# A change to a kernel

A Trainium2 kernel in Tile. Each change is traced through the code before it is run; then its result is given, and at the end why.

## The inputs

From the reference program:

~~~python
D_MODEL = 1024
BATCH = 1
SEQ = 256
DEPTH = 2
N_HEADS = 16
HEAD_DIM = D_MODEL // N_HEADS
ROPE_DIM = HEAD_DIM // 4
ROPE_THETA = 500000.0
ATTN_SCALE = HEAD_DIM ** -0.5
DILATED_PAIRS = ((128, 1), (512, 4), (2048, 16))
N_DIL = len(DILATED_PAIRS)
BAND_BLOCK = 128
MOBA_BLOCK = 256
MOBA_TOPK = 3
MOBA_QCHUNK = 128
D_FF = 2816
CONV_WIDTH = 3
RMS_EPS = 1e-6
N_LAYERS_A = (DEPTH + 1) // 2
N_LAYERS_B = DEPTH // 2
kernel_name = "hybrid_dilated_moba_convffn"
_drawn_inputs = setup_inputs
def setup_inputs(seed: int = 0) -> dict:
    key = jax.random.key(seed)
    ks = jax.random.split(key, 16)
    hd_all = N_HEADS * HEAD_DIM
    def w(k, shape, fan_in):
        return jax.random.normal(k, shape, jnp.float32) * fan_in ** -0.5
    def gain(k, shape):
        return 1.0 + 0.1 * jax.random.normal(k, shape, jnp.float32)
    return {
        'x': jax.random.normal(ks[0], (BATCH, SEQ, D_MODEL), jnp.float32),
        'attn_norm': gain(ks[1], (DEPTH, D_MODEL)),
        'a_w_qkv': w(ks[2], (N_LAYERS_A, D_MODEL, 3 * N_DIL * hd_all), D_MODEL),
        'a_q_norm': gain(ks[3], (N_LAYERS_A, N_DIL, HEAD_DIM)),
        'a_k_norm': gain(ks[4], (N_LAYERS_A, N_DIL, HEAD_DIM)),
        'a_w_o': w(ks[5], (N_LAYERS_A, hd_all, D_MODEL), hd_all),
        'b_w_qkv': w(ks[6], (N_LAYERS_B, D_MODEL, 3 * hd_all), D_MODEL),
        'b_q_norm': gain(ks[7], (N_LAYERS_B, HEAD_DIM)),
        'b_k_norm': gain(ks[8], (N_LAYERS_B, HEAD_DIM)),
        'b_w_o': w(ks[9], (N_LAYERS_B, hd_all, D_MODEL), hd_all),
        'ffn_norm': gain(ks[10], (DEPTH, D_MODEL)),
        'ffn_w_up': w(ks[11], (DEPTH, D_MODEL, 2 * D_FF), D_MODEL),
        'ffn_conv_w': w(ks[12], (DEPTH, CONV_WIDTH, 2 * D_FF), CONV_WIDTH),
        'ffn_conv_b': 0.01 * jax.random.normal(ks[13], (DEPTH, 2 * D_FF), jnp.float32),
        'ffn_w_down': w(ks[14], (DEPTH, D_FF, D_MODEL), D_FF),
    }
def setup_inputs(seed=0):
    import zlib
    import numpy as np
    out = dict(_drawn_inputs(seed))
    spreads = {}
    factors = {'a_q_norm': 2.836,
     'a_k_norm': 2.823,
     'b_q_norm': 3.488,
     'b_k_norm': 3.897,
     'ffn_conv_b': 5.261}
    for name, (base, spread) in spreads.items():
        noise = np.random.default_rng([zlib.crc32(name.encode()), seed]).standard_normal(out[name].shape)
        drawn = base * np.exp(spread * noise) if base else spread * noise
        out[name] = __import__('jax').numpy.asarray(drawn.astype(out[name].dtype))
    for name, factor in factors.items():
        out[name] = (out[name] * factor).astype(out[name].dtype)
    return out
~~~

## The kernel

This version passes the check below.

~~~python
from contextlib import ExitStack
import numpy as np
import concourse.bass as bass
import concourse.tile as tile
from concourse import mybir
from concourse.masks import make_identity
from concourse._compat import with_exitstack
F32 = mybir.dt.float32
F32R = mybir.dt.float32r
I32 = mybir.dt.int32
AF = mybir.ActivationFunctionType
ALU = mybir.AluOpType
AX = mybir.AxisListType
P = 128
D = 1024
S = 256
NH = 16
HD = 64
NG = 3
DFF = 2816
NFB = DFF // P
PK = 8 + 128 + 128 + 2 * 8 * NFB
EPS = 1e-6
HS = 4
SW = HS * HD
NSEC = NH // HS
NEG = -1.0e30
PAIRS = ((128, 1), (512, 4), (2048, 16))
RAW, WB, QB, TB, AHEAD = 4, 8, 5, 6, 5
FINE, WARM = 4, 9
PUMPS = (0, 0, 1, 2, 1, 1, 1, 0, 2, 1, 1)
OUT_UNITS = ((0, 0), (0, 1), (1, 0), (1, 1), (0, 2), (1, 2), (0, 3), (1, 3))
OUT_ORDER = (((1, 0, 0, 1), (1, 1, 0, 1), (2, 0, 2, 3), (0, 1, 2), (1, 0, 4, 5), (0, 0, 6), (0, 0, 7), (0, 1, 3), (1, 1, 4),
              (1, 1, 5), (0, 1, 6), (0, 1, 7)),
             tuple((1, 0, u) for u in range(8)) + tuple((int(u < 6), 1, u) for u in range(8)))
def r32(ap):
    return ap.bitcast(F32)
class Stream:
    def __init__(self, nc, pool, srcs):
        self.nc, self.pool, self.srcs = nc, pool, srcs
        self.raw, self.parts = [], []
        self.taken = self.free = self.done = 0
        self.gone = set()
    def load(self, n=RAW):
        while len(self.raw) < min(len(self.srcs), self.done + n):
            src = self.srcs[len(self.raw)]
            t = self.pool.tile(list(src.shape), F32, name="raw", bufs=RAW)
            if len(src.shape) > 3 and src.shape[2] > 1:
                for i in range(src.shape[1]):
                    self.nc.sync.dma_start(t[:, i], src[:, i])
            else:
                self.nc.sync.dma_start(t, src)
            self.raw.append(t)
    @staticmethod
    def pieces(i):
        return (slice(0, 1), slice(1, 2)) if i < FINE else (slice(None),)
    def start(self, n=1):
        for _ in range(n):
            if len(self.parts) < min(len(self.srcs), self.free + WB):
                raw = self.raw[len(self.parts)]
                hi = self.pool.tile(list(raw.shape), F32R, name="whi", bufs=WB)
                lo = self.pool.tile(list(raw.shape), F32R, name="wlo", bufs=WB)
                for i in self.pieces(len(self.parts)):
                    self.nc.scalar.activation(hi[:, i], raw[:, i], AF.Copy)
                self.parts.append((hi, lo))
    def finish(self, n=WB):
        while self.done < len(self.parts) and n > 0:
            n -= 1
            hi, lo = self.parts[self.done]
            for i in self.pieces(self.done):
                self.nc.vector.tensor_sub(lo[:, i], self.raw[self.done][:, i], r32(hi[:, i]))
            self.done += 1
            self.load()
    def pump(self, n=1):
        self.start(n)
        self.finish()
    def take(self, n):
        while len(self.parts) < self.taken + n:
            k = len(self.parts)
            self.pump()
            assert len(self.parts) > k
        self.taken += n
        return [(i, *self.parts[i]) for i in range(self.taken - n, self.taken)]
    def release(self, *units):
        self.gone.update(u[0] for u in units)
        while self.free in self.gone:
            self.free += 1
@with_exitstack
def trunk_kernel(ctx, tc, x, a_w_qkv, a_w_o, b_w_qkv, b_w_o, ffn_norm, ffn_w_up, ffn_w_down, gains, pack, mask_a, mask_b,
                 x_t, out):
    nc = tc.nc
    cp = ctx.enter_context(tc.tile_pool(name="cp", bufs=1))
    wp = ctx.enter_context(tc.tile_pool(name="wp", bufs=1))
    bp = ctx.enter_context(tc.tile_pool(name="bp", bufs=1))
    sp = ctx.enter_context(tc.tile_pool(name="sp", bufs=1))
    ps = ctx.enter_context(tc.tile_pool(name="ps", bufs=1, space=bass.MemoryType.PSUM))
    ctx.enter_context(tc.manual_schedule())
    def qkv_cols(w, k0, nk, c0, n, stride):
        row = w.shape[1]
        return bass.AP(tensor=w.tensor, offset=w.offset + k0 * P * row + c0,
                       ap=[[row, P], [P * row, nk], [stride, n], [1, SW]])
    def qkv_units(w, ng):
        h3 = ng * NH * HD
        for sec in range(NSEC):
            for g in range(ng):
                c0 = g * NH * HD + sec * SW
                yield from (qkv_cols(w, 2 * u, 2, c0, 2, h3) for u in range(4))
            c0 = 2 * h3 + sec * SW
            if ng == 3:
                yield from (qkv_cols(w, 2 * u, 2, c0, 2, NH * HD) for u in range(4))
                c0 += 2 * NH * HD
            yield from (qkv_cols(w, 4 * u, 4, c0, 1, SW) for u in range(2))
    def out_units(w):
        wv = w.rearrange("(k p) n -> p k n", p=P)
        for n, u in OUT_UNITS:
            yield wv[:, 2 * u:2 * u + 2, n * 512:(n + 1) * 512]
    NPAIR = NFB // 2
    NT = 3
    DOWNS = {f: (2 * f - 4, 2 * f - 3) for f in range(2, NPAIR - NT + 2)}
    def ffn_units(l):
        wu = ffn_w_up[l].rearrange("(k p) n -> p k n", p=P)
        wd = ffn_w_down[l].rearrange("(b p) n -> p b n", p=P)
        for f in range(NPAIR):
            for j in range(2):
                c0 = j * DFF + f * 2 * P
                yield from (wu[:, 4 * h:4 * h + 4, c0:c0 + 2 * P] for h in range(2))
            yield from (wd[:, b, :] for b in DOWNS.get(f, ()))
        for b in range(NFB - 2 * NT, NFB):
            yield wd[:, b, :]
    ws = Stream(nc, wp, [u for l, (q, ng, o) in enumerate(((a_w_qkv[0], NG, a_w_o[0]), (b_w_qkv[0], 1, b_w_o[0])))
                         for it in (qkv_units(q, ng), out_units(o), ffn_units(l)) for u in it])
    now = [0]
    first, pre, mid, post = {}, {}, {}, {}
    def at(table, dt, fn, *args):
        table.setdefault(now[0] + dt, []).append((fn, args))
    def turn(fn, pump=2):
        t = now[0]
        ws.start(min(pump, 1 if len(ws.parts) - ws.taken >= AHEAD else 2))
        for f, a in first.pop(t, ()):
            f(*a)
        ws.finish(1)
        for f, a in pre.pop(t, ()):
            f(*a)
        ws.finish()
        if fn is not None:
            fn()
        for f, a in post.pop(t, ()):
            f(*a)
        now[0] += 1
    xr = cp.tile([P, 2, D], F32, name="xr")
    def gain_row(l):
        g = cp.tile([P, D], F32, name="gain", bufs=1)
        nc.gpsimd.dma_start(g, ffn_norm[l:l + 1, :].to_broadcast([P, D]))
        return g
    def load_T(c, h):
        nc.sync.dma_start(x_T[c][:, h * 512:(h + 1) * 512], x_t[:, c, h * 512:(h + 1) * 512])
    gn = cp.tile([P, 2, 8], F32, name="gn")
    nc.sync.dma_start(gn, gains.rearrange("p (l k) -> p l k", l=2))
    x_T = [xr[:, c, :] for c in range(2)]
    load_T(0, 0)
    ident = cp.tile([P, P], F32, name="ident")
    make_identity(nc, ident)
    ones = cp.tile([P, 1], F32, name="ones")
    nc.gpsimd.memset(ones, 1.0)
    mhalf = cp.tile([P, 2 * HS], F32, name="mhalf")
    nc.gpsimd.memset(mhalf, -0.5)
    ws.load(2)
    load_T(1, 0)
    load_T(0, 1)
    ws.load(3)
    load_T(1, 1)
    ws.load(4)
    pk = cp.tile([P, PK], F32, name="pk")
    nc.sync.dma_start(pk, pack)
    mA = cp.tile([P, 768], F32, name="mA")
    mB = cp.tile([P, 384], F32, name="mB")
    gcol = pk[:, 0:8].rearrange("p (j g) -> p j g", j=2)
    tabs = [pk[:, 8 + 64 * l:72 + 64 * l].rearrange("p (c j d) -> p c j d", c=2, j=2) for l in range(2)]
    gbf = pk[:, 136:264].rearrange("p (m d) -> p m d", d=16)
    cwT = [pk[:, 264 + l * 176:440 + l * 176] for l in range(2)]
    CG = cp.tile([P, 2, 4, 2, 16], F32, name="CG")
    SG = cp.tile([P, 2, 4, 2, 16], F32, name="SG")
    gqk = cp.tile([P, 4], F32, name="gqk")
    def gain_tables():
        for tab, m0, m1 in ((tabs[0], 0, 6), (tabs[1], 6, 8)):
            for c in range(2):
                n = m1 - m0
                g = gbf[:, m0:m1]
                o = CG[:, c].rearrange("p g j d -> p (g j) d")[:, m0:m1]
                nc.gpsimd.tensor_mul(o, tab[:, c, 0:1, :].to_broadcast([P, n, 16]), g)
                o = SG[:, c].rearrange("p g j d -> p (g j) d")[:, m0:m1]
                nc.gpsimd.tensor_mul(o[:, :, 0:8], tab[:, c, 1:2, 0:8].to_broadcast([P, n, 8]), g[:, :, 8:16])
                nc.gpsimd.tensor_mul(o[:, :, 8:16], tab[:, c, 1:2, 8:16].to_broadcast([P, n, 8]), g[:, :, 0:8])
        nc.gpsimd.tensor_mul(gqk, gcol[:, 0, :], gcol[:, 1, :])
        nc.gpsimd.tensor_scalar(gqk, gqk, HD ** -0.5, None, op0=ALU.mult)
        nc.gpsimd.memset(gqk[0:16, :], HD ** -0.5)
        nc.gpsimd.memset(gqk[64:80, :], HD ** -0.5)
    def rsqrt_pool(ssq, scale, eps, keep=None):
        n = ssq.shape[-1]
        v = sp.tile([P, 2 * HS], F32, name="rs_v", bufs=2)[:, 0:n]
        nc.gpsimd.tensor_scalar(v, ssq, scale, eps, op0=ALU.mult, op1=ALU.add)
        y = sp.tile([P, 2 * HS], F32, name="rs_y", bufs=4)[:, 0:n] if keep is None else keep
        nc.gpsimd.tensor_tensor(y, v, mhalf[:, 0:n], op=ALU.pow)
        return y
    class Norm:
        def __init__(self, dst, c):
            self.dst, self.c = dst, c
            self.acc = sp.tile([P, 2], F32, name="nacc", bufs=2)
        def square(self, h):
            junk = sp.tile([P, 512], F32, name="sq", bufs=2)
            nc.scalar.activation(junk, xr[:, self.c, h * 512:(h + 1) * 512], AF.Square,
                                 accum_out=self.acc[:, h:h + 1])
        def flip(self, src, name="acc", bufs=3):
            t = ps.tile([P, 512], F32, name=name, bufs=bufs)
            for k in range(4):
                nc.tensor.transpose(t[:, k * P:(k + 1) * P], src[:, k * P:(k + 1) * P], ident)
            return t
    class FullNorm(Norm):
        def __init__(self, dst, c, gain):
            super().__init__(dst, c)
            self.gain = gain
        def scale(self):
            ssq = sp.tile([P, 1], F32, name="rn_s", bufs=4)
            nc.gpsimd.tensor_add(ssq, self.acc[:, 0:1], self.acc[:, 1:2])
            r = rsqrt_pool(ssq, 1.0 / D, EPS, sp.tile([P, 1], F32, name="rn_r", bufs=4))
            self.xn = []
            for h in range(2):
                xn = bp.tile([P, 512], F32, name="qk", bufs=4)
                sl = slice(h * 512, (h + 1) * 512)
                nc.vector.scalar_tensor_tensor(xn, xr[:, self.c, sl], r, self.gain[:, sl], op0=ALU.mult, op1=ALU.mult)
                self.xn.append(xn)
        def transpose(self, h):
            split_T(self.dst, h * 4, 4, self.c, self.flip(self.xn[h]))
    class LateNorm(Norm):
        def __init__(self, dst, c, gain):
            super().__init__(dst, c)
            self.gain = gain
        def scale(self):
            self.ssq = sp.tile([P, 1], F32, name="rn_s", bufs=4)
            nc.gpsimd.tensor_add(self.ssq, self.acc[:, 0:1], self.acc[:, 1:2])
            self.offset()
            self.factor()
        def offset(self):
            self.eps = sp.tile([P, 1], F32, name="rn_e", bufs=4)
            nc.gpsimd.tensor_scalar(self.eps, self.ssq, EPS / D, EPS * EPS, op0=ALU.mult, op1=ALU.add)
        def factor(self):
            self.r = rsqrt_pool(self.ssq, 1.0 / D, EPS, sp.tile([P, 1], F32, name="rn_r", bufs=4))
        def transpose(self, h):
            xg = bp.tile([P, 512], F32, name="qk", bufs=4)
            t = self.flip(xr[:, self.c, h * 512:(h + 1) * 512], ("S", "PT")[self.c], 2)
            g = self.gain[:, h * 4:h * 4 + 4, None].to_broadcast([P, 4, P])
            nc.vector.tensor_mul(xg.rearrange("p (k t) -> p k t", t=P), t.rearrange("p (k t) -> p k t", t=P), g)
            split_T(self.dst, h * 4, 4, self.c, xg)
    class FirstNorm(LateNorm):
        def __init__(self, dst, c, gain, src, ssq):
            self.dst, self.c, self.gain = dst, c, gain
            self.src, self.ssq, self.sq = src, ssq, []
        def split(self, k0, nk):
            cs = slice(self.c * P, (self.c + 1) * P)
            ks = [(self.dst[:, k, 0, cs], self.dst[:, k, 1, cs], self.src[:, k * P:(k + 1) * P], self.gain[:, k:k + 1])
                  for k in range(k0, k0 + nk)]
            for hi, lo, src, g in ks:
                nc.scalar.activation(hi, src, AF.Copy, scale=g)
            for hi, lo, src, g in ks:
                nc.vector.scalar_tensor_tensor(lo, src, g, r32(hi), op0=ALU.mult, op1=ALU.subtract)
        def square(self, h):
            sq = bp.tile([P, 512], F32, name="qk", bufs=4)
            nc.scalar.activation(sq, self.src[:, h * 512:(h + 1) * 512], AF.Square)
            self.sq.append(sq)
            if h == 1:
                (nc.gpsimd, nc.vector)[self.c].tensor_add(self.sq[0], *self.sq)
        def sums(self):
            acc = ps.tile([P, 512], F32, name="S", bufs=2)[:, 0:1]
            for k in range(4):
                nc.tensor.matmul(acc, self.sq[0][:, k * P:(k + 1) * P], ones, start=(k == 0), stop=(k == 3))
            nc.scalar.activation(self.ssq, acc, AF.Copy)
            self.offset()
    def split_T(dst, k0, nk, c, src_ps, spread=False):
        if spread:
            d = dst[:, k0:k0 + nk].rearrange("p k j (i a c) -> p j c k a i", a=2, c=2)[:, :, c]
            hi, lo = d[:, 0], d[:, 1]
            s = src_ps[:, 0:nk * P].rearrange("p (k a i) -> p k a i", a=2, i=64)
        else:
            cs = slice(c * P, (c + 1) * P)
            hi, lo = dst[:, k0:k0 + nk, 0, cs], dst[:, k0:k0 + nk, 1, cs]
            s = src_ps[:, 0:nk * P].rearrange("p (k t) -> p k t", t=P)
        nc.scalar.activation(hi, s, AF.Copy)
        nc.vector.tensor_sub(lo, s, r32(hi))
    def new_T():
        return cp.tile([P, 8, 2, S], F32R, name="xT", bufs=2)
    def new_acc():
        return ps.tile([P, 512], F32, name="acc", bufs=3)
    def mm3(acc, T, k, c, hi, lo, first, last):
        cs = slice(c * P, (c + 1) * P)
        nc.tensor.matmul(acc, T[:, k, 0, cs], hi, start=first, stop=False)
        nc.tensor.matmul(acc, T[:, k, 1, cs], hi, start=False, stop=False)
        nc.tensor.matmul(acc, T[:, k, 0, cs], lo, start=False, stop=last)
    def attention(xT, norms, ng, g0, mask):
        dil = ng == 3
        moff = 3 * P if dil else P
        aT = new_T()
        def product(n, done):
            nk = 4 // n
            nu = 8 // nk
            box = {}
            def part(c, u):
                def go():
                    if c == 0:
                        box[u] = ws.take(2)
                    if u == 0:
                        box["acc", c] = new_acc()
                    for i, (_, hi, lo) in enumerate(box[u]):
                        if i == 1:
                            for f, a in mid.pop(now[0], ()):
                                f(*a)
                        for kk in range(nk):
                            k = (u + i) * nk + kk
                            mm3(box["acc", c][:, 0:n * SW], xT, k, c, hi[:, kk].rearrange("p j n -> p (j n)"),
                                lo[:, kk].rearrange("p j n -> p (j n)"), k == 0, k == 7)
                    if c == 1:
                        ws.release(*box[u])
                    if u + 2 == nu:
                        done(c, box["acc", c])
                return go
            for c in range(2):
                for u in range(0, nu, 2):
                    yield part(c, u)
        def qk_block(g, res, rq):
            res.append(None)
            def done(c, acc):
                qk = bp.tile([P, 512], F32, name="qk", bufs=4)
                sq = sp.tile([P, 512], F32, name="sq", bufs=2)
                nc.scalar.activation(sq, acc, AF.Square)
                nc.scalar.activation(qk, acc, AF.Copy)
                at(first, 1, head_sums, c, qk, sq)
            def head_sums(c, qk, sq):
                ssq = sp.tile([P, 8], F32, name="qssq", bufs=2)
                nc.vector.tensor_reduce(ssq, sq.rearrange("p (h d) -> p h d", d=HD), axis=AX.X, op=ALU.add)
                rs = rsqrt_pool(ssq, 1.0 / HD, norms[c].eps)
                t4 = qk.rearrange("p (j h d) -> p j h d", j=2, d=HD)
                ra = sp.tile([P, 2, HS, 16], F32, name="ra", bufs=1)
                rb = sp.tile([P, 2, HS, 16], F32, name="rb", bufs=1)
                cg = CG[:, c, g0 + g]
                sg = SG[:, c, g0 + g]
                nc.vector.tensor_mul(ra, t4[:, :, :, 0:16], cg[:, :, None, :].to_broadcast([P, 2, HS, 16]))
                for lo_, hi_ in ((0, 8), (8, 0)):
                    nc.vector.tensor_mul(rb[:, :, :, lo_:lo_ + 8], t4[:, :, :, hi_:hi_ + 8],
                                         sg[:, :, None, lo_:lo_ + 8].to_broadcast([P, 2, HS, 8]))
                nc.vector.tensor_add(t4[:, :, :, 0:16], ra, rb)
                at(first, 1, factors, c, qk, rs)
            def factors(c, qk, rs):
                h0 = 0 if dil else HS
                if not dil:
                    rq[c] = rs
                t3 = qk.rearrange("p (h d) -> p h d", d=HD)[:, h0:]
                nc.vector.tensor_mul(t3, t3, rs[:, h0:, None].to_broadcast([P, 8 - h0, HD]))
                at(post, 1, transpose, c, qk)
            def transpose(c, qk):
                if c == 0:
                    if dil and g > 0:
                        res[g] = [bp.tile([P, 2, 2, P], F32R, name="t0", bufs=TB) for _ in range(2)]
                    elif dil:
                        res[g] = [*(bp.tile([P, 2, 2, S], F32R, name="kT", bufs=QB) for _ in range(2)),
                                  bp.tile([P, 2, S], F32R, name="kL", bufs=2)]
                    else:
                        res[g] = (bp.tile([P, 2, 2, P], F32R, name="t0", bufs=TB),
                                  bp.tile([P, 2, 2, P], F32R, name="t0", bufs=TB),
                                  bp.tile([P, 2, 2, S], F32R, name="kT", bufs=QB))
                tp = new_acc()
                for i in range(4):
                    nc.tensor.transpose(tp[:, i * P:(i + 1) * P], qk[:, i * P:(i + 1) * P], ident)
                q = tp[:, 0:2 * P].rearrange("p (r t) -> p r t", r=2)
                k = tp[:, 2 * P:4 * P].rearrange("p (r t) -> p r t", r=2)
                gk = gqk[:, g0 + g:g0 + g + 1]
                cs = slice(c * P, (c + 1) * P)
                copies, subs = [], []
                def plain(t0):
                    copies.extend(((r32(t0[:, 0]), q, 1.0), (r32(t0[:, 1]), k, gk)))
                def split(hi, lo, src, scale):
                    copies.append((hi, src, 1.0 if scale is None else scale))
                    subs.append((hi, lo, src, scale))
                if dil and g > 0:
                    plain(res[g][c])
                elif dil:
                    qT, kT, kL = res[g]
                    for e in range(2):
                        r, o = slice(e * HD, e * HD + HD), slice(HD - e * HD, P - e * HD)
                        copies.append((kT[r, e, :, cs], k[r], gk[r]))
                        copies.append((qT[r, e, :, cs], q[r], 1.0))
                        subs.append((kT[r, e, :, cs], kL[r, :, cs], k[r], gk[r]))
                        subs.append((qT[r, e, :, cs], qT[o, e, :, cs], q[r], None))
                        at(post, 4 + e, nc.gpsimd.tensor_copy, kT[o, e, :, cs], kT[r, e, :, cs])
                else:
                    t0, q1, kT = res[g]
                    split(kT[:, :, 0, cs], kT[:, :, 1, cs], k, gk)
                    if c == 0:
                        plain(t0)
                    else:
                        split(q1[:, 0], q1[:, 1], q, None)
                for o, src, scale in copies:
                    nc.scalar.activation(o, src, AF.Copy, scale=scale)
                at(first, 1, second_parts, subs)
            def second_parts(subs):
                for hi, lo, src, scale in subs:
                    if scale is None:
                        nc.vector.tensor_sub(lo, src, r32(hi))
                    else:
                        nc.vector.scalar_tensor_tensor(lo, src, scale, r32(hi), op0=ALU.mult, op1=ALU.subtract)
            yield from product(2, done)
        def v_block(n, res):
            def done(c, acc):
                rt = norms[c].r
                if n == 2 or not dil:
                    res[c] = [bp.tile([P, SW], F32, name="v1", bufs=4)]
                    nc.scalar.activation(res[c][0], acc[:, 0:SW], AF.Copy, scale=rt)
                if n == 2:
                    t = bp.tile([P, 2, SW], F32, name="v2", bufs=3)
                    res[c].append(t)
                    for a in range(2):
                        r = slice(a * 64, (a + 1) * 64)
                        nc.scalar.activation(t[r, a], acc[r, SW:2 * SW], AF.Copy, scale=rt[r])
                elif dil:
                    t = res[c][1]
                    for a in range(2):
                        r = slice(a * 64, (a + 1) * 64)
                        nc.scalar.activation(t[64 - a * 64:128 - a * 64, a], acc[r, 0:SW], AF.Copy, scale=rt[r])
            yield from product(n, done)
        O = {}
        def step_A(sec, c, heads, qkT, v, rq):
            S2 = [ps.tile([P, 512], F32, name="S", bufs=2) for _ in range(2)]
            n = 3 * P if dil else (c + 1) * P
            cs = slice(c * P, (c + 1) * P)
            for i in range(0, len(heads), 2):
                two = [(S2[h % 2], i // 2 * n, slice(h % 2 * HD, h % 2 * HD + HD), h // 2) for h in heads[i:i + 2]]
                if not dil and c == 0:
                    t0 = qkT[0][0]
                    for s2, o, rows, pr in two:
                        nc.tensor.matmul(s2[:, o:o + n], r32(t0[rows, 0, pr]), r32(t0[rows, 1, pr]),
                                         start=True, stop=True)
                    continue
                if dil:
                    qT, kT, kL = qkT[0]
                    for e, (s2, o, rows, pr) in enumerate(two):
                        nc.tensor.matmul(s2[:, o:o + S], qT[:, e, pr, cs], kT[:, e, pr], start=True, stop=False)
                    for e, (s2, o, rows, pr) in enumerate(two):
                        nc.tensor.matmul(s2[:, o:o + S], qT[rows, e, pr, cs], kL[rows, pr], start=False, stop=True)
                else:
                    for a, b in ((0, 0), (1, 0), (0, 1)):
                        for s2, o, rows, pr in two:
                            nc.tensor.matmul(s2[:, o:o + S], qkT[0][1][rows, a, pr], qkT[0][2][rows, pr, b],
                                             start=(a + b == 0), stop=(b == 1))
                if dil:
                    for a in range(2):
                        r = slice(a * 64, (a + 1) * 64)
                        for j in range(2):
                            t = qkT[1 + (a + j) % 2][c]
                            for s2, o, rows, pr in two:
                                oj = o + S + j * 64
                                nc.tensor.matmul(s2[r, oj:oj + 64], r32(t[rows, 0, pr, r]), r32(t[rows, 1, pr, r]),
                                                 start=True, stop=True)
            at(first, 1, step_E, sec, c, heads, v, rq, S2, n)
        def step_E(sec, c, heads, v, rq, S2, n):
            den = sp.tile([P, 4], F32, name="den", bufs=2)
            sm = bp.tile([P, 768], F32, name="sm", bufs=2)
            mx = sp.tile([P, 4], F32, name="mx", bufs=2)
            nb_ = sp.tile([P, 4], F32, name="nbias", bufs=2)
            m = len(heads)
            for i, h in enumerate(heads):
                o = i // 2 * n
                nc.vector.tensor_tensor_reduce(
                    out=sm[:, i * n:(i + 1) * n], in0=S2[h % 2][:, o:o + n], in1=mask[:, c * moff:c * moff + n],
                    op0=ALU.add, op1=ALU.max, scale=1.0, scalar=-3.0e38, accum_out=mx[:, i:i + 1])
            if dil:
                nc.vector.tensor_scalar_mul(nb_[:, 0:m], mx[:, 0:m], -1.0)
            else:
                f = rq[c][:, heads[0]:heads[0] + m]
                nc.vector.scalar_tensor_tensor(nb_[:, 0:m], mx[:, 0:m], -1.0, f, op0=ALU.mult, op1=ALU.mult)
            for i, h in enumerate(heads):
                sl = slice(i * n, (i + 1) * n)
                nc.scalar.activation(sm[:, sl], sm[:, sl], AF.Exp, bias=nb_[:, i:i + 1],
                                     scale=1.0 if dil else rq[c][:, h:h + 1], accum_out=den[:, i:i + 1])
            at(first, 1, step_R, heads, sm, den, n)
            at(post, 1 if dil or sec < NSEC - 1 else 2, step_T, sec, c, heads, v, sm, n)
        def step_R(heads, sm, den, n):
            rd = sp.tile([P, 4], F32, name="rd", bufs=2)
            nc.vector.reciprocal(rd[:, 0:len(heads)], den[:, 0:len(heads)])
            for i in range(len(heads)):
                sl = slice(i * n, (i + 1) * n)
                nc.vector.tensor_scalar(sm[:, sl], sm[:, sl], rd[:, i:i + 1], None, op0=ALU.mult)
        def step_T(sec, c, heads, v, sm, n):
            tot = n * len(heads)
            Tp = [ps.tile([P, 512], F32, name="PT", bufs=2) for _ in range((tot + 511) // 512)]
            for b in range(tot // P):
                o = b % 4 * P
                nc.tensor.transpose(Tp[b // 4][:, o:o + P], sm[:, b * P:(b + 1) * P], ident)
            at(pre, 1, step_V, sec, c, heads, v, Tp, tot)
        def step_V(sec, c, heads, v, Tp, tot):
            pT = bp.tile([P, 768], F32, name="pT", bufs=2)
            for i, t in enumerate(Tp):
                w = min(512, tot - i * 512)
                nc.scalar.activation(pT[:, i * 512:i * 512 + w], t[:, 0:w], AF.Copy)
            at(post, 1, step_C, sec, c, heads, v, pT)
        def step_C(sec, c, heads, v, pT):
            if heads[0] == 0:
                O[sec, c] = ps.tile([P, 512], F32, name="O", bufs=1)
            nblk = 3 if dil else c + 1
            for i in range(0, len(heads), 2):
                blocks = [(b, slice(0, P), v[b][0]) for b in range(2 if dil else nblk)]
                if dil:
                    blocks[1:1] = [(2, slice(a * 64, a * 64 + 64), v[c][1][:, a]) for a in range(2)]
                for n, (b, q, vb) in enumerate(blocks):
                    for j, h in enumerate(heads[i:i + 2]):
                        o, p = h // 2 * P, ((i + j) * nblk + b) * P
                        nc.tensor.matmul(O[sec, c][j * HD:(j + 1) * HD, o + q.start:o + q.stop],
                                         vb[:, h * HD:(h + 1) * HD], pT[:, p + q.start:p + q.stop],
                                         start=(n == 0), stop=(n == len(blocks) - 1))
            if heads[-1] == HS - 1:
                at(first, 1, split_T, aT, sec * 2, 2, c, O[sec, c], dil)
        if dil:
            plan = [(13, 0, (0, 1)), (17, 0, (2, 3)), (22, 1, (0, 1)), (26, 1, (2, 3))]
            last = [(13, 0, (0, 1)), (14, 0, (2, 3)), (15, 1, (0, 1)), (16, 1, (2, 3))]
        else:
            plan = [(5, 0, (0, 1, 2, 3)), (7, 1, (0, 1)), (9, 1, (2, 3))]
            last = [(5, 0, (0, 1, 2, 3)), (9, 1, (0, 1)), (11, 1, (2, 3))]
        pumps = PUMPS if dil else (2, 0, 0, 2, 1, 2)
        for sec in range(NSEC):
            qk, v, rq = [], [None, None], {}
            for s, c, heads in (plan if sec < NSEC - 1 else last):
                at(post, s + (1 if sec == 0 and ng == 1 and c == 1 else 0), step_A, sec, c, heads, qk, v, rq)
            gens = [qk_block(g, qk, rq) for g in range(ng)] + ([v_block(2, v)] if ng == 3 else []) + [v_block(1, v)]
            fns = [fn for gen in gens for fn in gen]
            if sec == 0:
                fns[0:5] = [fns[i] for i in ((0, 2, 1, 3, 4) if dil else (0, 1, 4, 2, 3))]
            for i, fn in enumerate(fns):
                turn(fn, pumps[i] if sec == 0 and i < len(pumps) else 2)
        return aT
    def out_proj(l, aT, dst):
        gain = gain_row(l)
        acc, units = {}, {}
        norms = [FullNorm(dst, c, gain) for c in range(2)]
        def piece(c, *idx):
            def go():
                for n, u in idx:
                    if c == 0:
                        units[n, u] = ws.take(1)[0]
                    _, hi, lo = units[n, u]
                    if u == 0:
                        acc[c, n] = ps.tile([P, 512], F32, name="acc" if c == 0 else "S", bufs=3 - c)
                    for kk in range(2):
                        k = 2 * u + kk
                        mm3(acc[c, n], aT, k, c, hi[:, kk], lo[:, kk], k == 0, k == 7)
                    if c == 1:
                        ws.release(units[n, u])
                    if u == 3:
                        sl = xr[:, c, n * 512:(n + 1) * 512]
                        nc.vector.tensor_add(sl, acc[c, n], sl)
                        norms[c].square(n)
                        if n == 1:
                            norms[c].scale()
                            if c == 0:
                                at(post, 3, norms[c].transpose, 0)
                                at(post, 3, norms[c].transpose, 1)
            return go
        for pump, c, *us in OUT_ORDER[l]:
            turn(piece(c, *(OUT_UNITS[u] for u in us)), pump)
        at(mid, 1, norms[1].transpose, 0)
        at(post, 1, norms[1].transpose, 1)
    def ffn(xT, l, end):
        cw = cwT[l]
        dacc = []
        acts, dw = {}, {}
        st0 = [{"acc": ps.tile([P, 512], F32, name="PT", bufs=2)} for _ in range(2)]
        box = {}
        def first_up(c, j):
            def go():
                if c == 0:
                    box[j] = ws.take(2)
                if j == 0:
                    box["acc"] = new_acc()
                acc = box["acc"]
                for k in range(8):
                    if k == 4:
                        for f, a in mid.pop(now[0], ()):
                            f(*a)
                    _, hi, lo = box[j][k // 4]
                    mm3(acc[:, j * S:(j + 1) * S], xT, k, c, hi[:, k % 4], lo[:, k % 4], k == 0, k == 7)
                if c == 1:
                    ws.release(*box[j])
                if j == 1:
                    u = bp.tile([P, 512], F32, name="qk", bufs=4)
                    nc.scalar.activation(u, acc, AF.Copy)
                    at(post, 1, flip, c, u)
            return go
        def flip(c, u):
            for j in range(2):
                for e in range(2):
                    o = e * S + c * P
                    nc.tensor.transpose(st0[j]["acc"][:, o:o + P], u[:, j * S + e * P:j * S + e * P + P], ident)
            if c == 1:
                for j in range(2):
                    st0[j]["t"] = bp.tile([P, 512], F32, name="qk", bufs=4)
                    at(pre, 1 + 2 * j, conv, 0, j, st0[j])
        def up(f, j, e, st):
            def go():
                if e == 0:
                    st["u"], st["acc"] = ws.take(2), new_acc()
                    st["t"] = bp.tile([P, 512], F32, name="qk", bufs=4)
                o = st["acc"][:, e * S:(e + 1) * S]
                for k in range(8):
                    _, hi, lo = st["u"][k // 4]
                    es = slice(e * P, (e + 1) * P)
                    nc.tensor.matmul(o, hi[:, k % 4, es], xT[:, k, 0], start=(k == 0), stop=False)
                    nc.tensor.matmul(o, hi[:, k % 4, es], xT[:, k, 1], start=False, stop=False)
                    nc.tensor.matmul(o, lo[:, k % 4, es], xT[:, k, 0], start=False, stop=(k == 7))
                if e == 1:
                    ws.release(*st["u"])
                    at(first if f == NPAIR - 1 and j else pre, 1, conv, f, j, st)
            return go
        def conv(f, j, st):
            t = st["t"]
            us = [st["acc"][:, e * S:(e + 1) * S] for e in range(2)]
            ts = [t[:, e * S:(e + 1) * S] for e in range(2)]
            bs = [j * NFB + 2 * f + e for e in range(2)]
            for u, o, b in zip(us, ts, bs):
                nc.scalar.activation(o, u, AF.Identity, bias=cw[:, 132 + b:133 + b], scale=cw[:, 88 + b:89 + b])
            for d, first_tap in ((1, 44), (2, 0)):
                for u, o, b in zip(us, ts, bs):
                    nc.vector.scalar_tensor_tensor(o[:, d:S], u[:, 0:S - d], cw[:, first_tap + b:first_tap + b + 1],
                                                   o[:, d:S], op0=ALU.mult, op1=ALU.add)
            if j == 0:
                nc.scalar.activation(st["t"], st["t"], AF.Silu)
                acts[f] = st["t"]
            else:
                g = acts[f]
                nc.vector.tensor_mul(g, g, st["t"])
                ah = bp.tile([P, 2, 512], F32R, name="kT", bufs=QB)
                nc.scalar.activation(ah[:, 0], g, AF.Copy)
                nc.vector.tensor_sub(ah[:, 1], g, r32(ah[:, 0]))
                acts[f] = ah
        def down(b, c, ns=(0, 1)):
            f, e = divmod(b, 2)
            cs = slice(e * S + c * P, e * S + (c + 1) * P)
            if not dacc:
                dacc.extend([ps.tile([P, 512], F32, name=t, bufs=2) for _ in range(2)] for t in ("S", "PT"))
            if b not in dw:
                dw[b] = ws.take(1)[0]
            _, hi, lo = dw[b]
            for n in ns:
                o = dacc[c][n]
                sl = slice(n * 512, (n + 1) * 512)
                nc.tensor.matmul(o, acts[f][:, 0, cs], hi[:, sl], start=(b == 0), stop=False)
                nc.tensor.matmul(o, acts[f][:, 1, cs], hi[:, sl], start=False, stop=False)
                nc.tensor.matmul(o, acts[f][:, 0, cs], lo[:, sl], start=False, stop=(b == NFB - 1))
            if c == 1 and ns[-1] == 1:
                ws.release(dw[b])
        def downs(b):
            def go():
                for c in range(2):
                    down(b, c)
            return go
        for c in range(2):
            for j in range(2):
                turn(first_up(c, j), c + j)
        for f in range(1, NPAIR):
            for j in range(2):
                st = {}
                for e in range(2):
                    turn(up(f, j, e, st), 1 if f == 1 and (j, e) != (1, 0) else 2)
                    if j == 1 and f in DOWNS:
                        turn(downs(DOWNS[f][e]))
        rest = list(range(NFB - 2 * NT, NFB))
        def tail(c, bs, ns):
            def go():
                for b in bs:
                    down(b, c, ns)
                if bs[-1] == NFB - 1:
                    for n in ns:
                        end(c, n, dacc[c][n])
            return go
        for pump, c, b, *ns in ((1, 0, 0, 0, 1), (1, 0, 2, 0, 1), (0, 1, 0, 0, 1), (2, 0, 4, 0), (1, 0, 4, 1),
                                (0, 1, 2, 0, 1), (0, 1, 4, 0), (0, 1, 4, 1)):
            turn(tail(c, rest[b:b + 2], ns), pump)
    xT = new_T()
    ssq = sp.tile([P, 2], F32, name="rn_s2", bufs=1)
    norms = [FirstNorm(xT, c, gn[:, 0], x_T[c], ssq[:, c:c + 1]) for c in range(2)]
    def factors():
        r = rsqrt_pool(ssq, 1.0 / D, EPS, sp.tile([P, 2], F32, name="rn_r2", bufs=1))
        for c in range(2):
            norms[c].r = r[:, c:c + 1]
    def ready(n):
        for h in range(2):
            n.transpose(h)
    def unit():
        ws.start(1)
        ws.finish(1)
    warm = ps.tile([P, 512], F32, name="PT", bufs=2)
    nc.scalar.activation(sp.tile([P, 512], F32, name="sq", bufs=2)[:, 0:P], ident, AF.Copy)
    for i in range(WARM):
        nc.tensor.matmul(warm[:, 0:P], ident, ident, start=True, stop=True)
    norms[0].split(0, 2)
    unit()
    norms[0].split(2, 2)
    unit()
    norms[1].split(0, 4)
    for h in range(2):
        norms[0].square(h)
    norms[0].split(4, 4)
    def second_halves():
        unit()
        norms[1].split(4, 4)
        unit()
        for h in range(2):
            norms[1].square(h)
    at(post, 0, gain_tables)
    at(mid, 1, second_halves)
    at(mid, 2, norms[0].sums)
    at(mid, 3, norms[1].sums)
    at(post, 6, factors)
    at(post, 6, nc.sync.dma_start, mA, mask_a)
    at(post, 20, nc.sync.dma_start, mB, mask_b)
    aT = attention(xT, norms, NG, 0, mA)
    for c in range(2):
        nc.gpsimd.dma_start(xr[:, c, :], x[0, c * P:(c + 1) * P, :])
    xT = new_T()
    out_proj(0, aT, xT)
    xT2 = new_T()
    norms2 = [LateNorm(xT2, c, gn[:, 1]) for c in range(2)]
    def end0(c, n, acc):
        sl = xr[:, c, n * 512:(n + 1) * 512]
        nc.vector.tensor_add(sl, acc, sl)
        norms2[c].square(n)
        if n == 1:
            norms2[c].scale()
            if c == 0:
                at(post, 1, ready, norms2[0])
    ffn(xT, 0, end0)
    at(pre, 2, ready, norms2[1])
    aT = attention(xT2, norms2, 1, 3, mB)
    xT = new_T()
    out_proj(1, aT, xT)
    def end1(c, n, acc):
        m = 2 if c and n else 1
        w = 512 // m
        for i in range(m):
            sl = slice(n * 512 + i * w, n * 512 + (i + 1) * w)
            nc.vector.tensor_add(xr[:, c, sl], acc[:, i * w:(i + 1) * w], xr[:, c, sl])
            nc.sync.dma_start(out[0, c * P:(c + 1) * P, sl], xr[:, c, sl])
    ffn(xT, 1, end1)
_INS = ["x", "a_w_qkv", "a_w_o", "b_w_qkv", "b_w_o", "ffn_norm", "ffn_w_up", "ffn_w_down"]
def _transposed(x):
    return x[0][_classes()].reshape(2, P, 8, P).transpose(3, 0, 2, 1).reshape(P, 2, 8 * P)
def _gains(norm):
    return norm.reshape(-1, P).T
def _rope():
    f = np.float32
    inv = f(500000.0) ** (-np.arange(0, 16, 2, dtype=f) / f(16))
    ang = np.arange(S, dtype=f)[:, None] * inv.astype(f)[None, :]
    cos, sin = np.cos(ang).astype(f), np.sin(ang).astype(f)
    return np.stack([np.concatenate([cos, cos], 1), np.concatenate([-sin, sin], 1)], 1)
def _pack(a_q_norm, a_k_norm, b_q_norm, b_k_norm, ffn_conv_w, ffn_conv_b):
    g = np.stack([np.concatenate([a_q_norm[0], b_q_norm]), np.concatenate([a_k_norm[0], b_k_norm])])
    col = np.tile(g.transpose(2, 0, 1).reshape(HD, 8), (2, 1))
    rope = _rope().reshape(S, 32)
    tab = [r.reshape(2, P, 32).transpose(1, 0, 2).reshape(P, 64) for r in (rope[_classes()], rope)]
    rows = np.broadcast_to(g[:, :, 0:16].transpose(1, 0, 2).reshape(1, 128), (P, 128))
    taps = np.concatenate([ffn_conv_w, ffn_conv_b[:, None]], 1).reshape(2, 4 * 2 * NFB, P)
    return np.concatenate([col, *tab, rows, taps[0].T, taps[1].T], 1)
def _classes():
    return np.concatenate([np.arange(r, S, 4) for r in (0, 2, 1, 3)])
def _constants():
    f = np.float32
    t = np.arange(S)[:, None]
    s = np.arange(S)[None, :]
    d = t - s
    ms = [np.where((d >= 0) & (d % dil == 0) & (d <= w), f(0), f(NEG)).astype(f) for w, dil in PAIRS]
    o = _classes()
    mask_a = []
    for c in range(2):
        q = o[c * P:(c + 1) * P]
        mask_a.append(ms[0][q][:, o])
        A, B = q[:64], q[64:]
        mask_a.append(np.block([[ms[1][A][:, A], ms[2][A][:, A]], [ms[2][B][:, B], ms[1][B][:, B]]]))
    mask_a = np.concatenate(mask_a, 1)
    caus = np.where(d >= 0, f(0), f(NEG)).astype(f)
    mask_b = np.concatenate([caus[:P, :P], caus[P:, :]], 1)
    return {"mask_a": mask_a, "mask_b": mask_b}
def kernel(**inputs):
    import concourse.bacc as _bacc
    from concourse.bass_utils import run_bass_kernel_spmd as _run
    nc = _bacc.Bacc("TRN2", target_bir_lowering=False, num_devices=1)
    arrays, args = {}, []
    inputs = {k: np.asarray(v) for k, v in inputs.items()}
    small = ("a_q_norm", "a_k_norm", "b_q_norm", "b_k_norm", "ffn_conv_w", "ffn_conv_b")
    more = {"gains": _gains(inputs["attn_norm"]), "pack": _pack(*(inputs[k] for k in small)), **_constants(), "x_t": _transposed(inputs["x"])}
    for name in _INS + list(more):
        a = np.ascontiguousarray(more[name] if name in more else inputs[name])
        arrays[f"in_{name}_dram"] = a
        args.append(nc.dram_tensor(f"in_{name}_dram", a.shape, mybir.dt.from_np(a.dtype), kind="ExternalInput").ap())
    args.append(nc.dram_tensor("out_0_dram", (1, S, D), F32, kind="ExternalOutput").ap())
    with tile.TileContext(nc) as tc:
        trunk_kernel(tc, *args)
    r = _run(nc, [arrays], core_ids=[0])
    return r.results[0]["out_0_dram"]
~~~

## The check

Each version is built for the chip and then run in the instruction-level simulator with its race detector on. The run must end, and the outputs must be finite and agree with the reference within bounds. A version can fail by a data race, a semaphore race, a deadlock, NaN or inf, wrong values, a read of memory that it has not written, or a refusal by the build. The simulator fills memory that was never written with NaN and refuses most reads of bytes that still belong to an earlier tile. Tile gives a tile its slot at its first write; tiles of one tag take their slots in the order in which the code first writes them, while other ready work may be reordered; a deadlock over slots is found when the kernel is built.

## Change 1, to the kernel above

~~~diff
--- before.py
+++ after.py
@@ -109,7 +109,8 @@
             if ng == 3:
                 yield from (qkv_cols(w, 2 * u, 2, c0, 2, NH * HD) for u in range(4))
                 c0 += 2 * NH * HD
-            yield from (qkv_cols(w, 4 * u, 4, c0, 1, SW) for u in range(2))
+            if sec % 2 == 0:
+                yield from (qkv_cols(w, 2 * u, 2, c0, 2, SW) for u in range(4))
     def out_units(w):
         wv = w.rearrange("(k p) n -> p k n", p=P)
         for n, u in OUT_UNITS:
@@ -120,7 +121,8 @@
     def ffn_units(l):
         wu = ffn_w_up[l].rearrange("(k p) n -> p k n", p=P)
         wd = ffn_w_down[l].rearrange("(b p) n -> p b n", p=P)
-        for f in range(NPAIR):
+        yield from (qkv_cols(ffn_w_up[l], 2 * u, 2, 0, 2, DFF) for u in range(4))
+        for f in range(1, NPAIR):
             for j in range(2):
                 c0 = j * DFF + f * 2 * P
                 yield from (wu[:, 4 * h:4 * h + 4, c0:c0 + 2 * P] for h in range(2))
@@ -299,9 +301,7 @@
         dil = ng == 3
         moff = 3 * P if dil else P
         aT = new_T()
-        def product(n, done):
-            nk = 4 // n
-            nu = 8 // nk
+        def product(done):
             box = {}
             def part(c, u):
                 def go():
@@ -313,17 +313,17 @@
                         if i == 1:
                             for f, a in mid.pop(now[0], ()):
                                 f(*a)
-                        for kk in range(nk):
-                            k = (u + i) * nk + kk
-                            mm3(box["acc", c][:, 0:n * SW], xT, k, c, hi[:, kk].rearrange("p j n -> p (j n)"),
+                        for kk in range(2):
+                            k = (u + i) * 2 + kk
+                            mm3(box["acc", c], xT, k, c, hi[:, kk].rearrange("p j n -> p (j n)"),
                                 lo[:, kk].rearrange("p j n -> p (j n)"), k == 0, k == 7)
                     if c == 1:
                         ws.release(*box[u])
-                    if u + 2 == nu:
+                    if u == 2:
                         done(c, box["acc", c])
                 return go
             for c in range(2):
-                for u in range(0, nu, 2):
+                for u in (0, 2):
                     yield part(c, u)
         def qk_block(g, res, rq):
             res.append(None)
@@ -406,25 +406,37 @@
                         nc.vector.tensor_sub(lo, src, r32(hi))
                     else:
                         nc.vector.scalar_tensor_tensor(lo, src, scale, r32(hi), op0=ALU.mult, op1=ALU.subtract)
-            yield from product(2, done)
-        def v_block(n, res):
+            yield from product(done)
+        def new_v():
+            return bp.tile([P, 2, SW], F32, name="v2", bufs=4)
+        def v_first(res):
             def done(c, acc):
                 rt = norms[c].r
-                if n == 2 or not dil:
-                    res[c] = [bp.tile([P, SW], F32, name="v1", bufs=4)]
-                    nc.scalar.activation(res[c][0], acc[:, 0:SW], AF.Copy, scale=rt)
-                if n == 2:
-                    t = bp.tile([P, 2, SW], F32, name="v2", bufs=3)
-                    res[c].append(t)
-                    for a in range(2):
-                        r = slice(a * 64, (a + 1) * 64)
-                        nc.scalar.activation(t[r, a], acc[r, SW:2 * SW], AF.Copy, scale=rt[r])
-                elif dil:
+                t = res[c][1] if res[c] else new_v()
+                res[c] = [bp.tile([P, SW], F32, name="v1", bufs=4), t]
+                nc.scalar.activation(res[c][0], acc[:, 0:SW], AF.Copy, scale=rt)
+                for a in range(2):
+                    r = slice(a * 64, (a + 1) * 64)
+                    nc.scalar.activation(t[r, a], acc[r, SW:2 * SW], AF.Copy, scale=rt[r])
+            yield from product(done)
+        def v_last(both):
+            def done(c, acc):
+                rt = norms[c].r
+                if not dil:
+                    t = new_v()
+                    nc.scalar.activation(t, acc.rearrange("p (s n) -> p s n", s=2), AF.Copy, scale=rt)
+                for i, res in enumerate(both):
+                    if not dil:
+                        res[c] = [t[:, i]]
+                        continue
+                    if not res[c]:
+                        res[c] = [None, new_v()]
                     t = res[c][1]
                     for a in range(2):
                         r = slice(a * 64, (a + 1) * 64)
-                        nc.scalar.activation(t[64 - a * 64:128 - a * 64, a], acc[r, 0:SW], AF.Copy, scale=rt[r])
-            yield from product(n, done)
+                        nc.scalar.activation(t[64 - a * 64:128 - a * 64, a], acc[r, i * SW:(i + 1) * SW], AF.Copy,
+                                             scale=rt[r])
+            yield from product(done)
         O = {}
         def step_A(sec, c, heads, qkT, v, rq):
             S2 = [ps.tile([P, 512], F32, name="S", bufs=2) for _ in range(2)]
@@ -520,14 +532,17 @@
             plan = [(13, 0, (0, 1)), (17, 0, (2, 3)), (22, 1, (0, 1)), (26, 1, (2, 3))]
             last = [(13, 0, (0, 1)), (14, 0, (2, 3)), (15, 1, (0, 1)), (16, 1, (2, 3))]
         else:
-            plan = [(5, 0, (0, 1, 2, 3)), (7, 1, (0, 1)), (9, 1, (2, 3))]
+            plan = [(7, 0, (0, 1, 2, 3)), (9, 1, (0, 1)), (11, 1, (2, 3))]
+            odd = [(5, 0, (0, 1, 2, 3)), (7, 1, (0, 1)), (9, 1, (2, 3))]
             last = [(5, 0, (0, 1, 2, 3)), (9, 1, (0, 1)), (11, 1, (2, 3))]
         pumps = PUMPS if dil else (2, 0, 0, 2, 1, 2)
+        vs = [[None, None] for _ in range(NSEC)]
         for sec in range(NSEC):
-            qk, v, rq = [], [None, None], {}
-            for s, c, heads in (plan if sec < NSEC - 1 else last):
-                at(post, s + (1 if sec == 0 and ng == 1 and c == 1 else 0), step_A, sec, c, heads, qk, v, rq)
-            gens = [qk_block(g, qk, rq) for g in range(ng)] + ([v_block(2, v)] if ng == 3 else []) + [v_block(1, v)]
+            qk, v, rq = [], vs[sec], {}
+            for s, c, heads in last if sec == NSEC - 1 else odd if sec % 2 and not dil else plan:
+                at(post, s, step_A, sec, c, heads, qk, v, rq)
+            gens = [qk_block(g, qk, rq) for g in range(ng)] + ([v_first(v)] if dil else [])
+            gens += [v_last(vs[sec:sec + 2])] if sec % 2 == 0 else []
             fns = [fn for gen in gens for fn in gen]
             if sec == 0:
                 fns[0:5] = [fns[i] for i in ((0, 2, 1, 3, 4) if dil else (0, 1, 4, 2, 3))]
@@ -571,24 +586,24 @@
         acts, dw = {}, {}
         st0 = [{"acc": ps.tile([P, 512], F32, name="PT", bufs=2)} for _ in range(2)]
         box = {}
-        def first_up(c, j):
+        def first_up(c, i):
             def go():
                 if c == 0:
-                    box[j] = ws.take(2)
-                if j == 0:
+                    box[i] = ws.take(2)
+                if i == 0:
                     box["acc"] = new_acc()
-                acc = box["acc"]
-                for k in range(8):
-                    if k == 4:
+                for k in range(4 * i, 4 * i + 4):
+                    if k == 2:
                         for f, a in mid.pop(now[0], ()):
                             f(*a)
-                    _, hi, lo = box[j][k // 4]
-                    mm3(acc[:, j * S:(j + 1) * S], xT, k, c, hi[:, k % 4], lo[:, k % 4], k == 0, k == 7)
+                    _, hi, lo = box[i][k // 2 % 2]
+                    mm3(box["acc"], xT, k, c, hi[:, k % 2].rearrange("p j n -> p (j n)"),
+                        lo[:, k % 2].rearrange("p j n -> p (j n)"), k == 0, k == 7)
                 if c == 1:
-                    ws.release(*box[j])
-                if j == 1:
+                    ws.release(*box[i])
+                if i == 1:
                     u = bp.tile([P, 512], F32, name="qk", bufs=4)
-                    nc.scalar.activation(u, acc, AF.Copy)
+                    nc.scalar.activation(u, box["acc"], AF.Copy)
                     at(post, 1, flip, c, u)
             return go
         def flip(c, u):
~~~

### Trace

1. Hunks in order.
- `qkv_units`: the last V units of a section now come only for even `sec`, four of [P,2,2,256] with stride SW.
- `ffn_units`: the f=0 units become four `qkv_cols` units with stride DFF.
- `product`: fixed at two k per unit and four units.
- `v_first`/`v_last` replace `v_block`; tag `v2` goes from 3 to 4 bufs.
- Plans: layer b gets 7/9/11 and `odd` 5/7/9, and the c==1 shift goes. `vs` is shared over sections.
- `first_up`: indexed by i (k half), 512 wide, and the `mid` pop moves from k==4 to k==2.

2. Weight stream. Even sections take 4 units per qk block, then (dil) 4 for `v_first` and 4 for `v_last`. `v_last` reads c0 = 2*h3+sec*SW, plus 2*NH*HD when ng is 3, with stride SW, so j=0 is sec and j=1 is sec+1. The generator yields in that same order, and `both` is `vs[sec:sec+2]`. The ffn units have j=0 at column 0 and j=1 at 2816, matching gate and up halves of `acc`. Each is 1024 fp32, as before. Units held: at most 6 in layer b section 0 (order 0,1,4,2,3), under WB=8, so the assert in `take` does not fire there.

3. Space. `v2` grows 2048 bytes, and the total is close, so in bytes with 32-byte padding.
- cp: 8192+4096+64+512+32+32+2464+3072+1536+1024+1024+32+32768 = 54848.
- wp: 20×4096 = 81920.
- bp: qk 8192, t0 12288, kT 20480, kL 4096, v1 4096, v2 8192, sm 6144, pT 6144 = 69632.
- sp: sq 4096, ra and rb 1024, the small ones 1024 = 6144.

The sum is 212544. The Trainium skill's SBUF page gives about 208 KiB usable. It fits by about 300 bytes.

4. Dilated V tiles. Section lengths are 20,16,20,16 turns, starting at 0,20,36,56. In section 0, `v_first` is done at turns 13 and 15, `v_last` at 17 and 19. The first `step_A` is post 13, then E 14, T 15, V 16, C post 17. Is the second half of `v[0][1]` there? The turn 17 fn writes it before post 17. For c=1, C is at 26 and 30, after 19. Section 1's `v2` tiles get their v_last halves at 17 and 19, and the rest at 33 and 35; its C starts at 37. Section 2 reuses section 0's `v2` from turn 49, last read at 30. At 53 and 55 it reuses section 1's, last read at 41 and 50. `v1` at 49 and 51 reuses slots last read at 30. All are free.

5. Other dilated tags, with the short gap 20→36. `t0` writes of section 2 fall at 44,46,48,50; by turn 50 all of section 1's tiles are free, last read by `step_A` at 46. `kL` at 41 reuses section 0's, last read at 26. `S` is taken at 42, 46, 49, and each E comes one turn later. `O`: section 1 splits at 51, section 2 allocates at 53. No cycle appears.

6. Layer 0 `out_proj` starts at 72. Section 3 `step_A` is at 69..72, C at 73..76, `split_T` at first 75 and first 77. Unit (0,3) for c=0 is index 5, turn 77; for c=1 it is index 10, turn 82. Both follow the splits. The `S` tile at turn 73 comes after that turn's `step_E`.

7. `first_up` and the `mid` table. `out_proj` ends with `at(mid, 1, norms[1].transpose, 0)` and `at(post, 1, norms[1].transpose, 1)`. Let T be `now[0]` there: the key is T+1. The ffn turns are T: (c0,i0), T+1: (c0,i1), T+2: (c1,i0), T+3: (c1,i1). The pop is under `if k == 2` inside `for k in range(4 * i, 4 * i + 4)`. Can turn T+1 reach it? There i=1, so k is 4,5,6,7, never 2. Turn T has k==2 but pops key T, which is empty. Turn T+2 pops key T+2. `turn` itself pops only first, pre and post. Key T+1 is therefore never popped.

8. Consequence. `norms[1].transpose(0)` is the only call that writes `xT[:, 0:4, :, 128:256]` for this tile, through `split_T(self.dst, 0, 4, 1, ...)`. `post` T+1 runs only half 1, k 4..7. At T+2, `first_up(1, 0)` issues `mm3(..., xT, k, 1, ...)` for k=0..3, reading `T[:, k, 0, 128:256]`. These bytes have no writer in this tile. The tag `xT` has 2 slots, and this is the third `new_T` (first xT, aT, this one), so the slot still carries the first layer's data there. That is certain on every schedule.

9. Layer b timing. Lengths are 8,4,8,4, starts 0,8,12,20, and `out_proj` starts at 24. Section 0: V done at 5 (c0) and 7 (c1). The c1 q/k is done at 4, transposed at post 7, second parts at first 8, and `step_A` c1 at 9. Sound. Odd section: c0 transpose post 4, `step_A` 5; c1 transpose post 6, second parts first 7, `step_A` post 7. Sound. `v2` here takes two tiles per pair of sections, within 4.

10. Last section of layer b. `last` puts `step_A` c0 at 25, where the old start 18 gave 23. E is 26; T is `post` 2 later, 28; V 29; C post 30; `split_T` first 31. `OUT_ORDER[1]` runs c=0 units one per turn from 24, so unit 6, (0,3), is at turn 30. It reads `aT` k=6,7, c=0, one turn before `split_T` is emitted at 31. This is a second read of unwritten tile bytes, reached later than step 8.

11. Operands. `v_last` copies [P,512] PSUM to a [P,2,256] fp32 tile on ScalarE with scale `rt`, which is legal. Matmuls are 512 fp32 columns, one bank. In `first_up` both halves form one group per bank, start at k=0 and stop at k=7, so no `start` clears another open group's bits.

12. Weighing. Space, stream order and the V tiles hold. Two faults leave reads without their writers: `xT` k 0..3 of the second token half in ffn 0 and again in ffn 1, because `k == 2` is never met in the i=1 turn, and `aT` k 6,7 in layer b. The first is met first and is certain. The forecast is a read of bytes not written in the tile, still holding an earlier tile's data; NaN or wrong values are the lesser alternatives.

Verdict before the run: it reads memory that it has not written, or goes out of bounds (chance of passing: 2 in 100).

### Result

The version read memory that it had not written, or went out of bounds.

~~~text
RuntimeError: Attempt to read data for sbuf tensor xT_3016 (id: 560) accessed memory that's potentially conflicting with
  - xT_107 (line 292, id: 21)
~~~

## Trying a fix

Steps 7 and 8: xT_3016 is likely layer 0's third `new_T`, and xT_107, whose line is 292, the first in its slot; `k == 2` misses i=1. Step 10's slip is mended too: a one-turn wait before `step_T` for c=0 splits at first 30, before that turn's read.

~~~diff
--- before.py
+++ after.py
@@ -493,5 +493,5 @@
                                      scale=1.0 if dil else rq[c][:, h:h + 1], accum_out=den[:, i:i + 1])
             at(first, 1, step_R, heads, sm, den, n)
-            at(post, 1 if dil or sec < NSEC - 1 else 2, step_T, sec, c, heads, v, sm, n)
+            at(post, 1 if dil or sec < NSEC - 1 or c == 0 else 2, step_T, sec, c, heads, v, sm, n)
         def step_R(heads, sm, den, n):
             rd = sp.tile([P, 4], F32, name="rd", bufs=2)
@@ -594,5 +594,5 @@
                     box["acc"] = new_acc()
                 for k in range(4 * i, 4 * i + 4):
-                    if k == 2:
+                    if k == 4 * i + 2:
                         for f, a in mid.pop(now[0], ()):
                             f(*a)
~~~

Turn T+1 now runs the pending transpose at k=6, before T+2 reads it, in both layers. In layer b the c=0 chain becomes A 25, E 26, R and T 27, V 28, C 29, split 30, ahead of unit (0,3). The previous `O` is split at 28, and the `PT` and `pT` slots are free. No space is added. The remaining risk is an uncounted slot order around `acc` in turns 24 to 26. Chance of passing: 88 in 100.

The patched version passed the check.

The pass confirms that the two edits suffice together under the check; neither was tried alone, nothing tested step 10's fault by itself, and the patched version was not run on a chip. By the code the patch cures both faults: each write is now emitted before its read. It gives up one turn between `step_E` and `step_T` for c=0 of layer b's last section. The c=1 wait stays, with its split at 37 before the read at 38.

## Why change 1 failed

A read belongs to the writes emitted before it, and most reads of bytes still owned by an earlier tile, these matmuls' among them, are refused; that refusal is the checker's. On a chip the code would be harmed too (not run): the matmuls would use an older tile's data. Before the change `range(8)` met `k == 4` in all four `first_up` turns, and layer b's last section started at 18, with its c=0 split at 29, ahead of the read at 30.

The trace in hindsight. The forecast was right. Steps 7 and 8 decided the failure: the `mid` entry's turn meets no popping k, and the tile is the third of a two-slot tag. The layer b `aT` of step 10 is the fifth `new_T`. The total of 212544 bytes in step 3 holds on recounting, and the build was not refused for space. Step 10's fault is real by the code, with 30 and 31 rightly counted. The first run stopped before it, and the patched version mends both faults together, so no run shows it alone.

To carry over. When a loop that drains a callback table at a fixed index is split over several turns, compute the key of every queued entry and check that the turn with that key reaches the index. When section lengths change, recount each producer's turn against the next phase's first read.
